# A change to a kernel

A Trainium2 kernel in Tile. Each change is traced through the code before it is run; then its result is given, and at the end why.

## The inputs

From the reference program:

~~~python
D_MODEL = 1024
BATCH = 1
SEQ = 128
DEPTH = 1
DEC_BATCH = 1
DEC_SEQ = 1024
PAST_LEN = 256
GRID_W = 64
N_HEADS_A = 4
HEAD_K = 128
HEAD_V = 128
D_A = N_HEADS_A * HEAD_V
CONV_K = 5
CHUNK = 64
N_GROUPS_B = 4
POOL_WINDOWS = (2, 4, 8, 16)
D_B = 512
GROUP_B = D_B // N_GROUPS_B
D_FF = 2816
N_MOD = 6
EPS = 1e-6
D_IN = 4 * D_A + 4 * N_HEADS_A + D_B + 2 * D_MODEL
kernel_name = "hybrid_deltanet_pool_diffusion_step"
_drawn_inputs = setup_inputs
def setup_inputs(seed: int = 0) -> dict:
    key = jax.random.key(seed)
    ks = jax.random.split(key, 24)
    f32 = jnp.float32
    def nrm(k, shape, scale):
        return jax.random.normal(k, shape, f32) * scale
    dt = jnp.exp(jax.random.uniform(ks[14], (DEPTH, 2, N_HEADS_A), f32, math.log(1e-3), math.log(1e-1)))
    return {
        'x_prompt': nrm(ks[0], (BATCH, SEQ, D_MODEL), 1.0),
        'x_sample': nrm(ks[1], (DEC_BATCH, DEC_SEQ, D_MODEL), 1.0),
        'state_delta': nrm(ks[2], (DEC_BATCH, DEPTH, 2, N_HEADS_A, HEAD_K, HEAD_V), HEAD_K ** -0.5),
        'c': nrm(ks[3], (DEC_BATCH, D_MODEL), 1.0),
        'c_ctx': nrm(ks[4], (D_MODEL,), 1.0),
        'w_mod': nrm(ks[5], (DEPTH, D_MODEL, N_MOD * D_MODEL), 0.5 * D_MODEL ** -0.5),
        'b_mod': nrm(ks[6], (DEPTH, N_MOD * D_MODEL), 0.01),
        'g_pre_mix': 1.0 + nrm(ks[7], (DEPTH, D_MODEL), 0.02),
        'g_post_mix': 1.0 + nrm(ks[8], (DEPTH, D_MODEL), 0.02),
        'g_pre_ffn': 1.0 + nrm(ks[9], (DEPTH, D_MODEL), 0.02),
        'g_post_ffn': 1.0 + nrm(ks[10], (DEPTH, D_MODEL), 0.02),
        'w_in': nrm(ks[11], (DEPTH, D_MODEL, D_IN), D_MODEL ** -0.5),
        'conv_w': nrm(ks[12], (DEPTH, CONV_K, 3 * D_A), CONV_K ** -0.5),
        'a_log': jnp.log(jax.random.uniform(ks[13], (DEPTH, 2, N_HEADS_A), f32, 1.0, 16.0)),
        'dt_bias': dt + jnp.log(-jnp.expm1(-dt)),
        'g_onorm': 1.0 + nrm(ks[15], (DEPTH, HEAD_V), 0.02),
        'w_a_proj': nrm(ks[16], (DEPTH, D_A, D_MODEL), D_A ** -0.5),
        'w_pool': nrm(ks[17], (DEPTH, N_GROUPS_B, GROUP_B, GROUP_B), GROUP_B ** -0.5),
        'pool_scale': 1.0 + nrm(ks[18], (DEPTH, D_B), 0.02),
        'w_b_proj': nrm(ks[19], (DEPTH, D_B, D_MODEL), D_B ** -0.5),
        'w_o': nrm(ks[20], (DEPTH, D_MODEL, D_MODEL), D_MODEL ** -0.5),
        'w_up': nrm(ks[21], (DEPTH, D_MODEL, 2 * D_FF), D_MODEL ** -0.5),
        'w_down': nrm(ks[22], (DEPTH, D_FF, D_MODEL), D_FF ** -0.5),
    }
def setup_inputs(seed=0):
    import zlib
    import numpy as np
    out = dict(_drawn_inputs(seed))
    spreads = {}
    factors = {'state_delta': 5.954,
     'b_mod': 2.935,
     'g_post_mix': 8.0,
     'g_pre_ffn': 22.248,
     'g_post_ffn': 32.565,
     'g_onorm': 37.376,
     'pool_scale': 25.844}
    for name, (base, spread) in spreads.items():
        noise = np.random.default_rng([zlib.crc32(name.encode()), seed]).standard_normal(out[name].shape)
        drawn = base * np.exp(spread * noise) if base else spread * noise
        out[name] = __import__('jax').numpy.asarray(drawn.astype(out[name].dtype))
    for name, factor in factors.items():
        out[name] = (out[name] * factor).astype(out[name].dtype)
    return out
~~~

## The kernel

This version passes the check below. Parts that the changes do not touch are left out, as marked.

~~~python
from collections import deque
from contextlib import ExitStack
import numpy as np
import concourse.bass as bass
import concourse.tile as tile
from concourse import mybir
from concourse._compat import with_exitstack
F32 = mybir.dt.float32
F32R = mybir.dt.float32r
AF = mybir.ActivationFunctionType
ALU = mybir.AluOpType
PSUM = bass.MemoryType.PSUM
DRAM = bass.MemoryType.DRAM
P = 128
D = 1024
T_CTX = 128
T_LAT = 1024
T = T_CTX + T_LAT
NT = T // P
CH = 384
NCH = T // CH
H = 4
NFF = 22
GRID_W = 64
GRID_H = T_LAT // GRID_W
WINDOWS = (2, 4, 8, 16)
SL = 1160
EPS = 1e-6
SCALE = 128.0 ** -0.5
F_TR, F_GK, F_D1, F_SUB, F_D2, F_M, F_S1, F_S2, F_S3 = 500, 500, 5500, 850, 5500, 1000, 300, 600, 400
OFF_QKV, OFF_Z, OFF_AB, OFF_U, OFF_GA, OFF_GB = 0, 1536, 2048, 2064, 2576, 3600
C_ID, C_SU, C_SL, C_NU, C_NL, C_SEL = [P * i for i in range(6)]
NCONST = C_SEL + 2
C_U, C_L, C_ONE = 0, P, 2 * P
def tokpos(t):
    return t if t < T_CTX else t + 2
# ... lines 37 to 48 left out
    def counts(n, w):
        t = np.arange(n)
        return np.clip(t + w - w // 2, 0, n) - np.clip(t - w // 2, 0, n)
# ... lines 52 to 62 left out
def hybrid_layer(ctx: ExitStack, tc: tile.TileContext, ins, outs, dbg=None):
    nc = tc.nc
    PE, DVE, ACT, POOL, SP = nc.tensor, nc.vector, nc.scalar, nc.gpsimd, nc.sync
    I = ins
    y_ctx, y_lat, new_state = outs
    const = ctx.enter_context(tc.tile_pool(name="const", bufs=1))
    slots = ctx.enter_context(tc.tile_pool(name="slots", bufs=33))
    wts = ctx.enter_context(tc.tile_pool(name="wts", bufs=2))
    tmp = ctx.enter_context(tc.tile_pool(name="tmp", bufs=4))
    ps = ctx.enter_context(tc.tile_pool(name="ps", bufs=3, space=PSUM))
    dram = ctx.enter_context(tc.tile_pool(name="dram", bufs=1, space=DRAM))
    uid = [0]
    def slot(dtype=F32, name="s"):
        uid[0] += 1
        return slots.tile([P, SL], dtype, tag="s", name=f"{name}{uid[0]}")
    def small(shape, tag, bufs=4, dtype=F32):
        uid[0] += 1
        return tmp.tile(shape, dtype, tag=tag, bufs=bufs, name=f"{tag}{uid[0]}")
    def psd(name="d"):
        uid[0] += 1
        return ps.tile([P, 512], F32, tag="d", bufs=5, name=f"{name}{uid[0]}")
    def psg(name="g"):
        uid[0] += 1
        return ps.tile([P, 512], F32, tag="g", bufs=3, name=f"{name}{uid[0]}")
    def v3(ap, a, b, o=0):
        return ap[:, o:o + a * b].rearrange("p (a b) -> p a b", b=b)
    def bc_mid(ap, n):
        return ap.rearrange("p (o n) -> p o n", o=1).to_broadcast([ap.shape[0], n, ap.shape[1]])
    def bc_last(ap, n):
        return ap.rearrange("p (n o) -> p n o", o=1).to_broadcast([ap.shape[0], ap.shape[1], n])
    wq = []
# ... lines 94 to 96 left out
    def w_load():
# ... lines 98 to 102 left out
        t = wts.tile([P, 1024], F32, tag="raw", bufs=2, name=f"wraw{i}")
# ... lines 104 to 109 left out
        SP.dma_start(out=v, in_=src)
        wraw[i] = (t, n)
    def w_split():
# ... lines 113 to 119 left out
        hi = wts.tile([P, 1024], F32R, tag="hi", bufs=2, name=f"whi{i}")
        lo = wts.tile([P, 1024], F32R, tag="lo", bufs=2, name=f"wlo{i}")
# ... lines 122 to 124 left out
    def w_get():
        i = wstate["used"]
        while wstate["split"] <= i:
            w_split()
        wstate["used"] += 1
        return wsplit.pop(i)
    def w_ahead():
        while wstate["split"] <= wstate["used"] and wstate["split"] < len(wq):
            w_split()
        while wstate["raw"] < wstate["split"] + 2 and wstate["raw"] < len(wq):
            w_load()
    def split(src, hi, lo):
        ACT.activation(out=hi, in_=src, func=AF.Copy)
        DVE.tensor_tensor(out=lo, in0=src, in1=hi.bitcast(F32), op=ALU.subtract)
    def split_scaled(src, scale, bias, hi, lo):
        n = src.shape[-1]
        ACT.activation(out=hi, in_=src, func=AF.Identity, scale=scale, bias=bias if bias is not None else 0.0)
        t = small([P, CH], "sp", 2)
        if bias is not None:
            DVE.tensor_scalar(out=t[:, 0:n], in0=src, scalar1=scale, scalar2=bias, op0=ALU.mult, op1=ALU.add)
        else:
            DVE.tensor_scalar(out=t[:, 0:n], in0=src, scalar1=scale, scalar2=None, op0=ALU.mult)
        POOL.tensor_tensor(out=lo, in0=t[:, 0:n], in1=hi.bitcast(F32), op=ALU.subtract)
# ... lines 148 to 153 left out
        DVE.reciprocal(out=r, in_=s)
        DVE.tensor_tensor(out=a, in0=r, in1=r, op=ALU.mult)
        DVE.tensor_tensor(out=a, in0=a, in1=x, op=ALU.mult)
        DVE.tensor_scalar(out=a, in0=a, scalar1=-0.5, scalar2=1.5, op0=ALU.mult, op1=ALU.add)
        DVE.tensor_tensor(out=y, in0=r, in1=a, op=ALU.mult)
# ... lines 159 to 163 left out
    def rstd_cols(ss, n):
        x = small([P, 16], "rsx", 2)[:, 0:n]
        DVE.tensor_scalar(out=x, in0=ss, scalar1=1.0 / D, scalar2=EPS, op0=ALU.mult, op1=ALU.add)
        return sqrt_cols(x, n, True)
    def sumsq(src, acc):
        j = slot(name="junk")
        n = src.shape[-1]
        ACT.activation(out=j[:, 0:n], in_=src, func=AF.Square, accum_out=acc)
    def dump(name, src):
        if dbg is not None and name in dbg:
            SP.dma_start(out=dbg[name], in_=src)
    with tc.manual_schedule():
        cst = const.tile([P, NCONST], F32, name="cst")
        ident = cst[:, C_ID:C_ID + P]
        SP.dma_start(out=cst, in_=I["consts"])
        crow = slot(name="crow")[0:16, 0:P]
        SP.dma_start(out=crow[0:8], in_=I["c_ctx"].rearrange("(k p) -> k p", p=P))
        SP.dma_start(out=crow[8:16], in_=I["c"][0].rearrange("(k p) -> k p", p=P))
# ... lines 182 to 184 left out
        def vload(name, src):
            nonlocal r
            n = src.shape[0]
            SP.dma_start(out=vrow[r:r + n], in_=src)
            vpos[name] = r
            r += n
# ... lines 191 to 197 left out
        SP.dma_start(out=crw, in_=I["conv_w"][0].rearrange("t (m p) -> (t m) p", p=P))
        mod_src = I["w_mod"][0]
        def mod_load(v, n):
            tiles = []
            for kp in range(4):
                t = slot(name="wm")
                c0 = v * D + n * 512
                SP.dma_start(out=t[:, 0:D].rearrange("p (k n) -> p k n", k=2),
                             in_=mod_src[2 * kp * P:(2 * kp + 2) * P, c0:c0 + 512].rearrange("(k p) n -> p k n", p=P))
                tiles.append(t)
            return tiles
        def x_src(t):
            return I["x_prompt"][0] if t == 0 else I["x_sample"][0][(t - 1) * P:t * P]
        def x_load(c):
            out = []
            for t in range(3 * c, 3 * c + 3):
                x = slot(name="x")
                SP.dma_start(out=x[:, 0:D], in_=x_src(t))
                out.append(x)
            return out
# ... lines 218 to 220 left out
        xt += [x_load(1), x_load(2)]
        w_in = I["w_in"][0].rearrange("(k p) n -> p k n", p=P)
        w_a = I["w_a_proj"][0].rearrange("(k p) n -> p k n", p=P)
        w_b = I["w_b_proj"][0].rearrange("(k p) n -> p k n", p=P)
        w_o = I["w_o"][0].rearrange("(k p) n -> p k n", p=P)
        w_up = I["w_up"][0].rearrange("(k p) n -> p k n", p=P)
        w_dn = I["w_down"][0]
        def wcol(src, off, nk, n=P):
            wq.append((src[:, :, off:off + n], (P, nk, n)))
        GORD = (3, 2, 1, 0)
        GAS = ((0, 1), (2, 3), (4, 5), (6, 7))
        for g in GORD:
            wcol(w_in, OFF_U + g * P, 8)
        wcol(w_in, OFF_AB, 8, 16)
        for j in range(3):
            wcol(w_in, OFF_QKV + j * 512, 8)
        wq.append((I["w_pool"][0].rearrange("g c d -> c g d"), (P, 4, P)))
        for m in range(8):
            wcol(w_in, OFF_GB + m * P, 8)
            wcol(w_b, m * P, 4)
        for h in range(H):
            if h + 1 < H:
                for j in range(3):
                    wcol(w_in, OFF_QKV + j * 512 + (h + 1) * P, 8)
            wcol(w_in, OFF_Z + h * P, 8)
            for m in GAS[h]:
                wcol(w_in, OFF_GA + m * P, 8)
        for m in range(8):
            wcol(w_a, m * P, 4)
        for c in range(NCH):
            for n in range(2):
                for kp in range(4):
                    wq.append((w_o[:, 2 * kp:2 * kp + 2, n * 512:(n + 1) * 512], (P, 2, 512)))
        PH = 2
        NPH = NFF // PH
        for ph in range(NPH):
            for j in range(PH):
                f = ph * PH + j
                wcol(w_up, f * P, 8)
                wcol(w_up, 2816 + f * P, 8)
            for n in range(2):
                wq.append((w_dn[ph * PH * P:(ph + 1) * PH * P, n * 512:(n + 1) * 512].rearrange("(j p) n -> p j n", p=P),
                           (P, PH, 512)))
        vcol = const.tile([P, nvec], F32, name="vcol")
        pt = psd("vt")
        PE.transpose(pt[:, 0:nvec], vrow[0:nvec], ident[0:nvec, 0:nvec])
        ACT.copy(out=vcol, in_=pt[:, 0:nvec])
        ccol = const.tile([P, 60], F32, name="ccol")
        pt = psd("ct")
        PE.transpose(pt[:, 0:60], crw, ident[0:60, 0:60])
        ACT.copy(out=ccol, in_=pt[:, 0:60])
        csil = slot(name="csil")[0:16, 0:P]
        ACT.activation(out=csil, in_=crow, func=AF.Silu)
        pt = psd("cs")
        PE.transpose(pt[:, 0:16], csil, ident[0:16, 0:16])
        cT = const.tile([P, 8, 32], F32, name="cT")
        POOL.memset(cT, 0.0)
        DVE.tensor_copy(out=cT[:, :, 0:2], in_=pt[:, 0:16].rearrange("p (c k) -> p k c", c=2))
        pad = [const.tile([P, 1158], F32, name=f"pad{i}") for i in range(2)]
        for t in pad:
            POOL.memset(t[:, 0:2], 0.0)
            POOL.memset(t[:, 130:132], 0.0)
            POOL.memset(t[:, 1156:1158], 0.0)
        pad_i = [0]
        def vc(name, i):
            return vcol[:, vpos[name] + i:vpos[name] + i + 1]
        def mod_half(part, n, tiles):
            if True:
                pm = psd("mod")
                for k in range(8):
                    g = 32 * (k % 4)
                    PE.matmul(pm[g:g + 32, :], cT[:, k, :], tiles[k // 2][:, (k % 2) * 512:(k % 2 + 1) * 512],
                              start=(k < 4), stop=(k >= 4), tile_position=(0, g))
                DVE.tensor_copy(out=part[:, n * 512:(n + 1) * 512], in_=pm)
        def mod_cols(v, part, out):
            pm = psd("modc")
            for k in range(8):
                PE.matmul(pm[:, 2 * k:2 * k + 2], part[:, k * P:(k + 1) * P], cst[:, C_SEL:C_SEL + 2],
                          start=True, stop=True)
            b = vcol[:, vpos["b_mod"] + 8 * v:vpos["b_mod"] + 8 * v + 8]
            DVE.tensor_tensor(out=out, in0=pm[:, 0:16].rearrange("p (k c) -> p c k", c=2),
                              in1=bc_mid(b, 2), op=ALU.add)
        grow_d = dram.tile([4, D], F32, name="grow_d")
        def mod_rows(v, part, g_name, slot_i):
            ga, gb = slot(name="gra")[0:2, 0:D], slot(name="grb")[0:2, 0:D]
            SP.dma_start(out=ga, in_=I["b_mod"][0:1, v * D:(v + 1) * D].to_broadcast([2, D]))
            SP.dma_start(out=gb, in_=I[g_name].to_broadcast([2, D]))
            for n in range(2):
                pm = psd("modr")
                PE.matmul(pm[0:2, :], cst[:, C_SEL:C_SEL + 2], part[:, n * 512:(n + 1) * 512], start=True, stop=True)
                cs = slice(n * 512, (n + 1) * 512)
                DVE.tensor_tensor(out=ga[:, cs], in0=pm[0:2, :], in1=ga[:, cs], op=ALU.add)
                DVE.tensor_tensor(out=ga[:, cs], in0=ga[:, cs], in1=gb[:, cs], op=ALU.mult)
            SP.dma_start(out=grow_d[2 * slot_i:2 * slot_i + 2, :], in_=ga)
        A1 = const.tile([P, 2, 8], F32, name="A1")
        B1 = const.tile([P, 2, 8], F32, name="B1")
        A2 = const.tile([P, 2, 8], F32, name="A2")
        B2 = const.tile([P, 2, 8], F32, name="B2")
        def make_A(A, gname):
            g = vcol[:, vpos[gname]:vpos[gname] + 8]
            DVE.tensor_scalar(out=A, in0=A, scalar1=1.0, scalar2=None, op0=ALU.add)
            DVE.tensor_tensor(out=A, in0=A, in1=bc_mid(g, 2), op=ALU.mult)
        stat = const.tile([P, 6, 16], F32, name="stat")
        def x_norm(c):
            for i in range(3):
                sumsq(xt[c][i][:, 0:D], stat[:, 0, 3 * c + i:3 * c + i + 1])
            rs = rstd_cols(stat[:, 0, 3 * c:3 * c + 3], 3)
            for i in range(3):
                DVE.tensor_scalar(out=xt[c][i][:, 0:D], in0=xt[c][i][:, 0:D], scalar1=rs[:, i:i + 1], scalar2=None,
                                  op0=ALU.mult)
        x_norm(0)
        for v, tiles, out in ((1, wm1, A1), (0, wm0, B1)):
# ... lines 333 to 340 left out
        def norm_steps(c, xs, A, B, dst):
            for k in range(8):
                pt = psd("xT")
                for i in range(3):
                    PE.transpose(pt[:, i * P:(i + 1) * P], xs[i][:, k * P:(k + 1) * P], ident)
                hi, lo = dst(k)
                for a, b, cond in ([(0, P, 0), (P, CH, 1)] if c == 0 else [(0, CH, 1)]):
                    split_scaled(pt[:, a:b], A[:, cond, k:k + 1], B[:, cond, k:k + 1], hi[:, a:b], lo[:, a:b])
                yield
        def norm_chunk(c, xs, A, B, dst, fill=None):
            for _ in norm_steps(c, xs, A, B, dst):
                if fill:
                    fill(500)
        bg = deque()
        def flush_bg():
            while bg:
                bg.popleft()()
        def gemm(nk, act, evac, m=P, w=None, chunks=range(NCH)):
            hi, lo = w or w_get()
            for c in chunks:
                pt = psg()
                o = pt[0:m, 0:CH]
                for k in range(nk):
                    a_hi, a_lo = act(k, c)
                    wh, wl = hi[:, k * m:(k + 1) * m], lo[:, k * m:(k + 1) * m]
                    PE.matmul(o, wh, a_hi, start=(k == 0), stop=False)
                    PE.matmul(o, wh, a_lo, start=False, stop=False)
                    PE.matmul(o, wl, a_hi, start=False, stop=(k == nk - 1))
                    if c == 0 and k == 1 and w is None:
                        w_ahead()
                    if bg:
                        bg.popleft()()
                    yield 490
                evac(c, o)
        def h_dst(c):
            cs = slice(c * CH, (c + 1) * CH)
            return lambda k: (h_hi[k][:, cs], h_lo[k][:, cs])
        def h_at(k, c):
            return h_hi[k][:, c * CH:(c + 1) * CH], h_lo[k][:, c * CH:(c + 1) * CH]
        def conv_task(dst, m):
            pb = pad[pad_i[0] % 2]
            pad_i[0] += 1
            def evac(c, o):
                if c == 0:
                    ACT.copy(out=pb[:, 2:130], in_=o[:, 0:128])
                    ACT.copy(out=pb[:, 132:388], in_=o[:, 128:384])
                else:
                    ACT.copy(out=pb[:, 4 + c * CH:4 + (c + 1) * CH], in_=o)
# ... lines 389 to 392 left out
            def tap(t):
                DVE.scalar_tensor_tensor(out=dst[:, 0:n], in0=pb[:, t:t + n], scalar=w[t], in1=dst[:, 0:n],
                                         op0=ALU.mult, op1=ALU.add)
            def tap_pool(t):
                x = slot(name="tap")
                POOL.tensor_scalar(out=x[:, 0:n], in0=pb[:, t:t + n], scalar1=w[t], scalar2=None, op0=ALU.mult)
                POOL.tensor_tensor(out=dst[:, 0:n], in0=dst[:, 0:n], in1=x[:, 0:n], op=ALU.add)
# ... lines 400 to 404 left out
        def silu_pending():
            while silus:
                t = silus.pop()
                ACT.activation(out=t[:, 0:1154], in_=t[:, 0:1154], func=AF.Silu)
# ... lines 409 to 425 left out
        def pool_group(g, u, eng, queue):
            w = WINDOWS[g]
            p = w // 2
            def q(f, **kw):
                queue.append(lambda: getattr(eng, f)(**kw))
# ... lines 431 to 435 left out
            def pads(v, lo, hi):
                queue.append(lambda: eng.memset(lo, 0.0))
                queue.append(lambda: eng.memset(hi, 0.0))
# ... lines 439 to 441 left out
            LW = GRID_W + w
# ... lines 443 to 449 left out
            LH = GRID_H + w
# ... lines 451 to 463 left out
        def pool_split(g):
            s = d_raw.pop(g)
            hi, lo = slot(F32R, "dh"), slot(F32R, "dl")
            split(s[:, 0:T], hi[:, 0:T], lo[:, 0:T])
            d_act[g] = (hi, lo)
        def u_task(g):
            u = slot(name="u")
            def evac(c, o):
                ACT.copy(out=u[:, c * CH:(c + 1) * CH], in_=o)
            yield from gemm(8, h_at, evac)
            if g == 3:
                now = deque()
                pool_group(g, u, POOL, now)
                while now:
                    now.popleft()()
            else:
                pool_group(g, u, DVE, bg)
        abt = []
        def ab_task():
            abt.append(slot(name="ab"))
            abs_ = abt[0][0:16]
            def evac(c, o):
                ACT.copy(out=abs_[:, c * CH:(c + 1) * CH], in_=o)
            yield from gemm(8, h_at, evac, m=16)
        gcol = {}
        gc_d = dram.tile([72, P], F32, name="gc_d")
        def gate_prep(fill):
# ... lines 491 to 494 left out
            dtb = const.tile([P, 8], F32, name="dtb")
            alg = const.tile([P, 8], F32, name="alg")
# ... lines 497 to 499 left out
            def col(name):
                t = const.tile([P, 72], F32, name=name)
                gcol[name] = t
                return t
            def w3(t):
                return t.rearrange("p (j c) -> p j c", c=NT)
            xa, ax, e, s2, q, t1 = (slot(name="gp") for _ in range(6))
            xa, ax, e, s2, q, t1 = (t[:, 0:72] for t in (xa, ax, e, s2, q, t1))
            beta = col("beta")
            fill(1500)
            DVE.tensor_tensor(out=w3(xa), in0=ab[:, 0:8, :], in1=bc_last(dtb, NT), op=ALU.add)
            ACT.activation(out=w3(beta), in_=ab[:, 8:16, :], func=AF.Sigmoid)
            DVE.scalar_tensor_tensor(out=ax, in0=xa, scalar=-1.0, in1=xa, op0=ALU.mult, op1=ALU.max)
            ACT.activation(out=e, in_=ax, func=AF.Exp, scale=-1.0)
            DVE.tensor_scalar(out=t1, in0=e, scalar1=2.0, scalar2=None, op0=ALU.add)
            DVE.reciprocal(out=q, in_=t1)
# ... lines 516 to 521 left out
            DVE.scalar_tensor_tensor(out=q, in0=q, scalar=1.0, in1=t1, op0=ALU.add, op1=ALU.mult)
            DVE.tensor_scalar(out=xa, in0=xa, scalar1=0.0, scalar2=None, op0=ALU.max)
            DVE.scalar_tensor_tensor(out=q, in0=q, scalar=2.0, in1=xa, op0=ALU.mult, op1=ALU.add)
            ACT.activation(out=alg, in_=alg, func=AF.Exp)
            DVE.tensor_scalar(out=alg, in0=alg, scalar1=-1.0, scalar2=None, op0=ALU.mult)
            DVE.tensor_tensor(out=w3(q), in0=w3(q), in1=bc_last(alg, NT), op=ALU.mult)
            fill(4000)
            pc = psd("gc")
            sums = slot(name="sums")
            SP.dma_start(out=sums[:, 0:3 * P], in_=I["sums"])
            PE.matmul(pc[:, 0:36], sums[:, C_U:C_U + P], q[:, 0:36], start=True, stop=True)
            PE.matmul(pc[:, 36:72], sums[:, C_L:C_L + P], q[:, 36:72], start=True, stop=True)
            PE.matmul(pc[:, 72:144], sums[:, C_ONE:C_ONE + P], q, start=True, stop=True)
            gc = xa
            DVE.tensor_copy(out=gc, in_=pc[:, 0:72])
            DVE.tensor_scalar(out=col("ngc"), in0=gc, scalar1=-1.0, scalar2=None, op0=ALU.mult)
            DVE.tensor_tensor(out=t1, in0=pc[:, 72:144], in1=gc, op=ALU.subtract)
            ACT.activation(out=col("egc"), in_=gc, func=AF.Exp)
            ACT.activation(out=col("edl"), in_=t1, func=AF.Exp)
            ACT.activation(out=col("egl"), in_=pc[:, 72:144], func=AF.Exp)
            DVE.tensor_scalar(out=col("negc"), in0=gcol["egc"], scalar1=-1.0, scalar2=None, op0=ALU.mult)
            fill(1500)
            pr = psd("gcT")
            PE.transpose(pr[0:72, 0:P], gc, ident)
            gr = slot(name="gr")
            DVE.tensor_copy(out=gr[0:72, 0:P], in_=pr[0:72, 0:P])
            SP.dma_start(out=gc_d, in_=gr[0:72, 0:P])
        ya_hi, ya_lo = [None] * 4, [None] * 4
        def ya_load(k):
            s = slot(name="yr")
            SP.dma_start(out=s[:, 0:T], in_=ya_d[k])
            ya_hi[k], ya_lo[k] = slot(F32R, "yah"), slot(F32R, "yal")
            bg.append(lambda: split(s[:, 0:T], ya_hi[k][:, 0:T], ya_lo[k][:, 0:T]))
        sw_d = dram.tile([2, NT, 4, 32, 32], F32, name="sw_d")
        sx_d = dram.tile([2, NT, 4, 32, 32], F32, name="sx_d")
        ya_d = dram.tile([H, P, T], F32, name="ya_d")
        mb_d = dram.tile([8, P, T], F32, name="mb_d")
        sg_d = dram.tile([8, P, T], F32, name="sg_d")
        xn_d = dram.tile([T, D], F32, name="xn_d")
        D_next = {}
        def decay(h):
            out = []
            for d in range(2):
                t = slot(name="D")
                o = (d * 4 + h) * NT
                SP.dma_start(
                    out=v3(t, NT, P),
                    in_=gc_d[o:o + NT].rearrange("(o c) n -> o c n", o=1).to_broadcast([P, NT, P]),
                )
                cm = C_NU if d == 0 else C_NL
                POOL.tensor_tensor(out=v3(t, NT, P), in0=v3(t, NT, P), in1=bc_mid(cst[:, cm:cm + P], NT), op=ALU.add)
                out.append(t)
            D_next[h] = out
        def decay_exp(h, d):
            t = D_next[h][d]
            for c in range(NT):
                o = (d * 4 + h) * NT + c
                ACT.activation(out=t[:, c * P:(c + 1) * P], in_=t[:, c * P:(c + 1) * P], func=AF.Exp,
                               bias=gcol["ngc"][:, o:o + 1])
        def delta_head(h, qC, kC, vC, fill, prev_final):
            def tk(t, c):
                o = tokpos(c * P)
                return t[:, o:o + P]
            def gcs(name, d, c=None):
                o = (d * 4 + h) * NT
                return gcol[name][:, o:o + NT] if c is None else gcol[name][:, o + c:o + c + 1]
            if h == 0:
                dump("q0", qC[:, 0:1154])
                dump("k0", kC[:, 0:1154])
                dump("v0", vC[:, 0:1154])
            IN = D_next[h]
            ssk = small([P, 16], "ssk", 2)
            ssq = small([P, 16], "ssq", 2)
            kT, vT = slot(name="kT"), slot(name="vT")
            for c in range(NT):
# ... lines 597 to 600 left out
                DVE.tensor_copy(out=kT[:, c * P:(c + 1) * P], in_=pt[:, 0:P])
                ACT.copy(out=vT[:, c * P:(c + 1) * P], in_=pt[:, P:2 * P])
                j1 = small([P, P], "jk", 2)
                ACT.activation(out=j1, in_=pt[:, 0:P], func=AF.Square, accum_out=ssk[:, c:c + 1])
                j2 = small([P, P], "jk", 2)
                ACT.activation(out=j2, in_=pt[:, 2 * P:3 * P], func=AF.Square, accum_out=ssq[:, c:c + 1])
                fill(F_TR)
            if h == 0:
                for d in range(2):
                    decay_exp(0, d)
            ske = small([P, 16], "ske", 2)[:, 0:NT]
            sqe = small([P, 16], "sqe", 2)[:, 0:NT]
            rk = small([P, 16], "rk", 2)[:, 0:NT]
            DVE.tensor_scalar(out=ske, in0=ssk[:, 0:NT], scalar1=EPS, scalar2=None, op0=ALU.add)
            DVE.tensor_scalar(out=sqe, in0=ssq[:, 0:NT], scalar1=EPS, scalar2=None, op0=ALU.add)
            DVE.reciprocal(out=rk, in_=ske)
            bp, bn, bl = [], [], []
            for d in range(2):
                b1 = small([P, 16], f"bp{d}", 2)[:, 0:NT]
                b2 = small([P, 16], f"bn{d}", 2)[:, 0:NT]
                b3 = small([P, 16], f"bl{d}", 2)[:, 0:NT]
                DVE.tensor_tensor(out=b1, in0=gcs("beta", d), in1=rk, op=ALU.mult)
# ... lines 623 to 627 left out
            W = [slot(name="W") for _ in range(2)]
# ... lines 629 to 640 left out
            WD = slot(name="WD")
# ... lines 642 to 648 left out
            WB, XB = slot(name="WB"), slot(name="XB")
# ... lines 650 to 668 left out
            X = [slot(name="X") for _ in range(2)]
# ... lines 670 to 673 left out
            XT = v3(XT64, NT, 64)
            POOL.memset(XT64[:, 0:NT * 64], 0.0)
            XS = slot(name="XS")
# ... lines 677 to 764 left out
            S = [None, None]
# ... lines 766 to 770 left out
            def late_o():
                while late:
                    late.pop(0)()
            def update_o(d, c, p4, p5):
                o = oa[:, c * P:(c + 1) * P]
                if c not in seen:
                    if p4 is None:
                        ACT.copy(out=o, in_=p5)
                    else:
                        ACT.activation(out=o, in_=p4, func=AF.Copy, scale=gcs("egc", d, c))
                        DVE.tensor_tensor(out=o, in0=p5, in1=o, op=ALU.add)
                else:
                    DVE.tensor_tensor(out=o, in0=p5, in1=o, op=ALU.add)
                    if p4 is not None:
                        u = small([P, P], "ou", 2)
                        ACT.activation(out=u, in_=p4, func=AF.Copy, scale=gcs("egc", d, c))
                        POOL.tensor_tensor(out=o, in0=o, in1=u, op=ALU.add)
                    j1 = small([P, P], "jk", 2)
                    ACT.activation(out=j1, in_=o, func=AF.Square, accum_out=sso[:, c:c + 1])
                seen.add(c)
            def step(cf, cb):
                cc = (cf, cb)
                first, last = cf == 0, cf == 8
                r, v1, v2 = [None] * 2, [None] * 2, [None] * 2
                def half(t, d):
                    return t[:, d * P:(d + 1) * P]
                p4 = None
                if not first:
                    p1, p4 = psd("p1"), psd("p4")
                    for d in range(2):
                        PE.matmul(half(p1, d), tk(kC, cc[d]), S[d], start=True, stop=True)
                    for d in range(2):
                        c = cc[d]
                        r[d] = small([P, P], "rr", 3)
                        DVE.scalar_tensor_tensor(out=r[d], in0=half(p1, d), scalar=gcs("negc", d, c),
                                                 in1=vT[:, c * P:(c + 1) * P], op0=ALU.mult, op1=ALU.add)
                    for d in range(2):
                        PE.matmul(half(p4, d), tk(qC, cc[d]), S[d], start=True, stop=True)
                    fill(F_S1)
                else:
                    r = [vT[:, 0:P]] * 2
                late_o()
                p2 = psd("p2")
                for d in range(2):
                    c = cc[d]
                    PE.matmul(half(p2, d), X[d][:, c * P:(c + 1) * P], r[d], start=True, stop=True)
                for d in range(2):
                    c = cc[d]
                    v1[d] = small([P, P], "v1", 3)
                    DVE.tensor_scalar(out=v1[d], in0=half(p2, d), scalar1=bp[d][:, c:c + 1], scalar2=None,
                                      op0=ALU.mult)
                    if not last:
                        v2[d] = small([P, P], "v2", 3)
                        ACT.activation(out=v2[d], in_=half(p2, d), func=AF.Copy, scale=bl[d][:, c:c + 1])
                fill(F_S2)
                if not last:
                    p3 = psd("p3")
                    for d in range(2):
                        c = cc[d]
                        PE.matmul(half(p3, d), kT[:, c * P:(c + 1) * P], v2[d], start=True, stop=True)
                    for d in range(2):
                        if first:
                            so = small([P, P], "so", 1)
                            DVE.tensor_copy(out=so, in_=half(p3, d))
                            SP.dma_start(out=new_state[0, 0, d, h], in_=so)
                        else:
                            sn = small([P, P], "S", 4)
                            DVE.scalar_tensor_tensor(out=sn, in0=S[d], scalar=gcs("egl", d, cc[d]), in1=half(p3, d),
                                                     op0=ALU.mult, op1=ALU.add)
                            S[d] = sn
                p5 = psd("p5")
                for d in range(2):
                    c = cc[d]
                    PE.matmul(half(p5, d), IN[d][:, c * P:(c + 1) * P], v1[d], start=True, stop=True)
                for d in range(2):
                    late.append(lambda d=d, c=cc[d], a=half(p4, d) if p4 is not None else None, b=half(p5, d):
                                update_o(d, c, a, b))
                fill(F_S3)
            step(0, 0)
            if h + 1 < H:
                decay(h + 1)
            for t in range(8):
                step(1 + t, 8 - t)
                if h == H - 1 and t in (1, 3, 5):
                    ya_load(t // 2)
                if h + 1 < H and t in (2, 5):
                    decay_exp(h + 1, t // 4)
            late_o()
            if h == 0:
                dump("oa", oa[:, 0:T])
            def final():
                ms = small([P, 16], "ms", 2)[:, 0:NT]
                DVE.tensor_tensor(out=ms, in0=nq, in1=nq, op=ALU.mult)
                DVE.tensor_tensor(out=ms, in0=ms, in1=sso[:, 0:NT], op=ALU.mult)
                DVE.tensor_scalar(out=ms, in0=ms, scalar1=1.0 / P, scalar2=EPS, op0=ALU.mult, op1=ALU.add)
                ro = sqrt_cols(ms, NT, True)
                DVE.tensor_tensor(out=ro, in0=ro, in1=nq, op=ALU.mult)
                POOL.tensor_tensor(out=v3(oa, NT, P), in0=v3(oa, NT, P), in1=bc_last(ro, P), op=ALU.mult)
                yield
                ya = slot(name="ya")
                if h == H - 1:
                    ya_hi[h], ya_lo[h] = slot(F32R, "yah"), slot(F32R, "yal")
                for c in range(NCH):
                    pt = psd("oT")
                    for i in range(3):
                        t = 3 * c + i
                        PE.transpose(pt[:, i * P:(i + 1) * P], oa[:, t * P:(t + 1) * P], ident)
                    DVE.scalar_tensor_tensor(out=ya[:, c * CH:(c + 1) * CH], in0=pt[:, 0:CH], scalar=vc("g_onorm", 0),
                                             in1=zC[h][:, c * CH:(c + 1) * CH], op0=ALU.mult, op1=ALU.mult)
                    if h == H - 1:
                        cs = slice(c * CH, (c + 1) * CH)
                        split(ya[:, cs], ya_hi[h][:, cs], ya_lo[h][:, cs])
                    fill(500)
                if h < H - 1:
                    SP.dma_start(out=ya_d[h], in_=ya[:, 0:T])
                dump(f"ya{h}", ya[:, 0:T])
            return final()
        def run(g):
            for _ in g:
                pass
        qkvC = {}
        zC = {}
        def qkv_tasks(h):
            ts = [slot(name="qkv") for _ in range(3)]
            qkvC[h] = ts
            for j in range(3):
                yield from conv_task(ts[j], j * 4 + h)
        def z_task(h):
            z = slot(name="z")
            zC[h] = z
            def evac(c, o):
                ACT.activation(out=z[:, c * CH:(c + 1) * CH], in_=o, func=AF.Silu)
            yield from gemm(8, h_at, evac)
        def pool_proj():
            while len(d_act) < 3:
# ... lines 906 to 909 left out
            for g in (2, 1, 0, 3):
# ... lines 911 to 913 left out
                for c in range(NCH):
                    cs = slice(c * CH, (c + 1) * CH)
                    pt = psg()
                    wh, wl = hi[:, g * P:(g + 1) * P], lo[:, g * P:(g + 1) * P]
                    PE.matmul(pt[:, 0:CH], wh, dh[:, cs], start=True, stop=False)
                    PE.matmul(pt[:, 0:CH], wh, dl[:, cs], start=False, stop=False)
                    PE.matmul(pt[:, 0:CH], wl, dh[:, cs], start=False, stop=True)
                    split_scaled(pt[:, 0:CH], vc("pool_scale", g), None, yh[:, cs], yl[:, cs])
                    yield 490
        def yb_at(k, c):
            return yb_hi[k][:, c * CH:(c + 1) * CH], yb_lo[k][:, c * CH:(c + 1) * CH]
        def gb_task(m):
            sg = slot(name="sg")
            def evac1(c, o):
                ACT.activation(out=sg[:, c * CH:(c + 1) * CH], in_=o, func=AF.Sigmoid)
            def evac2(c, o):
                cs = slice(c * CH, (c + 1) * CH)
                DVE.tensor_tensor(out=sg[:, cs], in0=o, in1=sg[:, cs], op=ALU.mult)
            yield from gemm(8, h_at, evac1)
            yield from gemm(4, yb_at, evac2)
            SP.dma_start(out=mb_d[m], in_=sg[:, 0:T])
            dump(f"mb{m}", sg[:, 0:T])
        def ga_task(m):
            s = slot(name="sga")
            def evac(c, o):
                ACT.activation(out=s[:, c * CH:(c + 1) * CH], in_=o, func=AF.Sigmoid)
            yield from gemm(8, h_at, evac)
            SP.dma_start(out=sg_d[m], in_=s[:, 0:T])
        def mod_tasks():
            for i, v in enumerate((2, 4, 3, 5)):
                part = slot(name="part")
                for n in range(2):
                    tiles = mod_load(v, n)
                    yield from gb_task(2 * i + n)
                    mod_half(part, n, tiles)
                    yield 1900
                if v == 2:
                    mod_rows(2, part, "g_post_mix", 0)
                elif v == 4:
                    mod_cols(4, part, A2)
                    make_A(A2, "g_pre_ffn")
                elif v == 3:
                    mod_cols(3, part, B2)
                else:
                    mod_rows(5, part, "g_post_ffn", 1)
                yield 2500
        def mark(name):
            done.add(name)
            return
            yield
        done = set()
        def gemm_stream():
            for g in GORD:
                yield from u_task(g)
            yield from ab_task()
            yield from mark("ab")
            yield from qkv_tasks(0)
            yield from pool_proj()
            yield from mod_tasks()
            yield from mark("gb")
            for h in range(H):
                if h + 1 < H:
                    yield from qkv_tasks(h + 1)
                    yield from mark(f"qkv{h + 1}")
                yield from z_task(h)
                yield from mark(f"z{h}")
                for m in GAS[h]:
                    yield from ga_task(m)
            yield from mark("end")
        stream = gemm_stream()
        debt = [0.0]
        stopped = [None]
        def fill(ns):
            debt[0] += ns
            while debt[0] > 0 and "end" not in done:
                if stopped[0] in done:
                    debt[0] = 0.0
                    return
                x = next(stream, None)
                if x is None:
                    break
                debt[0] -= x
        def until(name):
            while name not in done:
                next(stream, None)
# ... lines 999 to 1007 left out
        decay(0)
        lo_eng[0] = POOL
        yb_hi = yb_lo = None
        final = iter(())
# ... lines 1012 to 1022 left out
        def ya_at(k, c):
            return ya_hi[k][:, c * CH:(c + 1) * CH], ya_lo[k][:, c * CH:(c + 1) * CH]
# ... lines 1025 to 1027 left out
        def pa_load(m):
            if m < 8:
                mb_t[m], sg_t[m] = slot(name="mbl"), slot(name="sgl")
                SP.dma_start(out=mb_t[m][:, 0:T], in_=mb_d[m])
                SP.dma_start(out=sg_t[m][:, 0:T], in_=sg_d[m])
        def pa_task(m):
            mb, sg = mb_t.pop(m), sg_t.pop(m)
            def evac(c, o):
                cs = slice(c * CH, (c + 1) * CH)
                ks = slice((m % 3) * CH, (m % 3 + 1) * CH)
                if m % 3 == 0:
                    mh[c][m // 3], ml[c][m // 3] = slot(F32R, "mh"), slot(F32R, "ml")
                DVE.tensor_tensor(out=sg[:, cs], in0=o, in1=sg[:, cs], op=ALU.mult)
                POOL.tensor_tensor(out=mb[:, cs], in0=sg[:, cs], in1=mb[:, cs], op=ALU.add)
                bg.append(lambda: split(mb[:, cs], mh[c][m // 3][:, ks], ml[c][m // 3][:, ks]))
            yield from gemm(4, ya_at, evac)
# ... lines 1044 to 1109 left out
            def dst(k):
                cs = slice((k % 3) * CH, (k % 3 + 1) * CH)
                return h2h[c][k // 3][:, cs], h2l[c][k // 3][:, cs]
            for _ in norm_steps(c, og, A2, B2, dst):
                yield 800
        def weave(main, other):
            for t in other:
                while t > 0:
                    x = next(main, None)
                    if x is None:
                        break
                    t -= x
            for _ in main:
                pass
# ... lines 1124 to 1126 left out
        def h2_at(k, c):
            cs = slice((k % 3) * CH, (k % 3 + 1) * CH)
            return h2h[c][k // 3][:, cs], h2l[c][k // 3][:, cs]
        acc_t = [None] * NT
        def up_tile(ff):
            sg = slot(name="sgu")
            fh, fl = slot(F32R, "fh"), slot(F32R, "fl")
            ff.append((fh, fl))
            def evac1(c, o):
                ACT.activation(out=sg[:, c * CH:(c + 1) * CH], in_=o, func=AF.Silu)
            def evac2(c, o):
                cs = slice(c * CH, (c + 1) * CH)
                DVE.tensor_tensor(out=sg[:, cs], in0=o, in1=sg[:, cs], op=ALU.mult)
                ACT.activation(out=fh[:, cs], in_=sg[:, cs], func=AF.Copy)
                POOL.tensor_tensor(out=fl[:, cs], in0=sg[:, cs], in1=fh[:, cs].bitcast(F32), op=ALU.subtract)
            return evac1, evac2
# ... lines 1143 to 1175 left out
        def fin_a(t):
            fin_x[t] = slot(name="xn")
            SP.dma_start(out=fin_x[t][:, 0:D], in_=xn_d[t * P:(t + 1) * P])
            sumsq(acc_t[t][:, 0:D], stat[:, 3, t:t + 1])
        def fin_b(t):
            fin_r[t] = rstd_cols(stat[:, 3, t:t + 1], 1)
        def fin_c(t):
            a, xr = acc_t[t], fin_x.pop(t)
            dst = y_ctx[0] if t == 0 else y_lat[0][(t - 1) * P:t * P]
            DVE.scalar_tensor_tensor(out=a[:, 0:D], in0=a[:, 0:D], scalar=fin_r.pop(t)[:, 0:1],
                                     in1=G2[0 if t == 0 else 1][:, 0:D], op0=ALU.mult, op1=ALU.mult)
            eng = POOL if t % 2 else DVE
            eng.tensor_tensor(out=a[:, 0:D], in0=a[:, 0:D], in1=xr[:, 0:D], op=ALU.add)
            SP.dma_start(out=dst, in_=a[:, 0:D])
# ... lines 1190 to 1221 left out
_INS = ["x_prompt", "x_sample", "state_delta", "c", "c_ctx", "w_mod", "b_mod", "g_pre_mix", "g_post_mix", "g_pre_ffn",
        "g_post_ffn", "w_in", "conv_w", "a_log", "dt_bias", "g_onorm", "w_a_proj", "w_pool", "pool_scale", "w_b_proj",
        "w_o", "w_up", "w_down"]
_OUTS = [((1, 128, 1024), "float32"), ((1, 1024, 1024), "float32"), ((1, 1, 2, 4, 128, 128), "float32")]
def kernel(**inputs):
# ... lines 1227 to 1232 left out
    for name, a in data.items():
        arrays[f"in_{name}_dram"] = a
        ins[name] = nc.dram_tensor(f"in_{name}_dram", a.shape, mybir.dt.from_np(a.dtype), kind="ExternalInput").ap()
    for i, (shape, dtype) in enumerate(_OUTS):
        dt = mybir.dt.from_np(np.dtype(dtype))
        outs.append(nc.dram_tensor(f"out_{i}_dram", shape, dt, kind="ExternalOutput").ap())
# ... lines 1239 to 1243 left out
~~~

## The check

Each version is built for the chip and then run in the instruction-level simulator with its race detector on. The run must end, and the outputs must be finite and agree with the reference within bounds. A version can fail by a data race, a semaphore race, a deadlock, NaN or inf, wrong values, a read of memory that it has not written, or a refusal by the build. The simulator fills memory that was never written with NaN and refuses most reads of bytes that still belong to an earlier tile. Tile gives a tile its slot at its first write; tiles of one tag take their slots in the order in which the code first writes them, while other ready work may be reordered; a deadlock over slots is found when the kernel is built. The race detector takes semaphore waits and drains, with what follows from them, as order. Queue order serves between TensorE's matmuls and transposes, except in the row-tile case below; on another engine it does not order a compute instruction's write after an earlier compute instruction's read, whatever the distance. It also counts as data races, when nothing orders them, two engines on one PSUM bank and 32-partition quadrant, reads included; two matmuls from different row tiles of one tiling mode into one bank and quadrant; and two Pool instructions in which different Q7 cores both read or both write the same 16 partitions, the cores being counted from each operand's start partition. A wait on an engine's compute instruction covers its earlier compute instructions. Most reads of SBUF or PSUM bytes last written under another tensor's name are refused, padding included.

## Change 1, to the kernel above

~~~diff
--- before.py
+++ after.py
@@ -228,7 +228,8 @@
         def wcol(src, off, nk, n=P):
             wq.append((src[:, :, off:off + n], (P, nk, n)))
         GORD = (3, 2, 1, 0)
-        GAS = ((0, 1), (2, 3), (4, 5), (6, 7))
+        gates = [(kind, m) for m in range(8) for kind in "ba"]
+        GATES = (gates[0:3], gates[3:6], gates[6:10], gates[10:16])
         for g in GORD:
             wcol(w_in, OFF_U + g * P, 8)
         wcol(w_in, OFF_AB, 8, 16)
@@ -236,15 +237,14 @@
             wcol(w_in, OFF_QKV + j * 512, 8)
         wq.append((I["w_pool"][0].rearrange("g c d -> c g d"), (P, 4, P)))
         for m in range(8):
-            wcol(w_in, OFF_GB + m * P, 8)
             wcol(w_b, m * P, 4)
         for h in range(H):
             if h + 1 < H:
                 for j in range(3):
                     wcol(w_in, OFF_QKV + j * 512 + (h + 1) * P, 8)
             wcol(w_in, OFF_Z + h * P, 8)
-            for m in GAS[h]:
-                wcol(w_in, OFF_GA + m * P, 8)
+            for kind, m in GATES[h]:
+                wcol(w_in, (OFF_GA if kind == "a" else OFF_GB) + m * P, 8)
         for m in range(8):
             wcol(w_a, m * P, 4)
         for c in range(NCH):
@@ -532,9 +532,8 @@
             PE.matmul(pc[:, 0:36], sums[:, C_U:C_U + P], q[:, 0:36], start=True, stop=True)
             PE.matmul(pc[:, 36:72], sums[:, C_L:C_L + P], q[:, 36:72], start=True, stop=True)
             PE.matmul(pc[:, 72:144], sums[:, C_ONE:C_ONE + P], q, start=True, stop=True)
-            gc = xa
+            gc = col("gc")
             DVE.tensor_copy(out=gc, in_=pc[:, 0:72])
-            DVE.tensor_scalar(out=col("ngc"), in0=gc, scalar1=-1.0, scalar2=None, op0=ALU.mult)
             DVE.tensor_tensor(out=t1, in0=pc[:, 72:144], in1=gc, op=ALU.subtract)
             ACT.activation(out=col("egc"), in_=gc, func=AF.Exp)
             ACT.activation(out=col("edl"), in_=t1, func=AF.Exp)
@@ -569,15 +568,14 @@
                     in_=gc_d[o:o + NT].rearrange("(o c) n -> o c n", o=1).to_broadcast([P, NT, P]),
                 )
                 cm = C_NU if d == 0 else C_NL
+                POOL.tensor_tensor(out=v3(t, NT, P), in0=v3(t, NT, P), in1=bc_last(gcol["gc"][:, o:o + NT], P),
+                                   op=ALU.subtract)
                 POOL.tensor_tensor(out=v3(t, NT, P), in0=v3(t, NT, P), in1=bc_mid(cst[:, cm:cm + P], NT), op=ALU.add)
                 out.append(t)
             D_next[h] = out
         def decay_exp(h, d):
             t = D_next[h][d]
-            for c in range(NT):
-                o = (d * 4 + h) * NT + c
-                ACT.activation(out=t[:, c * P:(c + 1) * P], in_=t[:, c * P:(c + 1) * P], func=AF.Exp,
-                               bias=gcol["ngc"][:, o:o + 1])
+            ACT.activation(out=t[:, 0:T], in_=t[:, 0:T], func=AF.Exp)
         def delta_head(h, qC, kC, vC, fill, prev_final):
             def tk(t, c):
                 o = tokpos(c * P)
@@ -816,12 +814,14 @@
                     PE.matmul(half(p2, d), X[d][:, c * P:(c + 1) * P], r[d], start=True, stop=True)
                 for d in range(2):
                     c = cc[d]
-                    v1[d] = small([P, P], "v1", 3)
-                    DVE.tensor_scalar(out=v1[d], in0=half(p2, d), scalar1=bp[d][:, c:c + 1], scalar2=None,
-                                      op0=ALU.mult)
                     if not last:
                         v2[d] = small([P, P], "v2", 3)
-                        ACT.activation(out=v2[d], in_=half(p2, d), func=AF.Copy, scale=bl[d][:, c:c + 1])
+                        DVE.tensor_scalar(out=v2[d], in0=half(p2, d), scalar1=bl[d][:, c:c + 1], scalar2=None,
+                                          op0=ALU.mult)
+                for d in range(2):
+                    c = cc[d]
+                    v1[d] = small([P, P], "v1", 3)
+                    ACT.activation(out=v1[d], in_=half(p2, d), func=AF.Copy, scale=bp[d][:, c:c + 1])
                 fill(F_S2)
                 if not last:
                     p3 = psd("p3")
@@ -922,17 +922,22 @@
                     yield 490
         def yb_at(k, c):
             return yb_hi[k][:, c * CH:(c + 1) * CH], yb_lo[k][:, c * CH:(c + 1) * CH]
+        def yb_task(m):
+            t = slot(name="sg")
+            def evac(c, o):
+                ACT.copy(out=t[:, c * CH:(c + 1) * CH], in_=o)
+            yield from gemm(4, yb_at, evac)
+            SP.dma_start(out=mb_d[m], in_=t[:, 0:T])
         def gb_task(m):
-            sg = slot(name="sg")
-            def evac1(c, o):
-                ACT.activation(out=sg[:, c * CH:(c + 1) * CH], in_=o, func=AF.Sigmoid)
-            def evac2(c, o):
+            t = slot(name="sg")
+            SP.dma_start(out=t[:, 0:T], in_=mb_d[m])
+            def evac(c, o):
                 cs = slice(c * CH, (c + 1) * CH)
-                DVE.tensor_tensor(out=sg[:, cs], in0=o, in1=sg[:, cs], op=ALU.mult)
-            yield from gemm(8, h_at, evac1)
-            yield from gemm(4, yb_at, evac2)
-            SP.dma_start(out=mb_d[m], in_=sg[:, 0:T])
-            dump(f"mb{m}", sg[:, 0:T])
+                ACT.activation(out=o, in_=o, func=AF.Sigmoid)
+                DVE.tensor_tensor(out=t[:, cs], in0=o, in1=t[:, cs], op=ALU.mult)
+            yield from gemm(8, h_at, evac)
+            SP.dma_start(out=mb_d[m], in_=t[:, 0:T])
+            dump(f"mb{m}", t[:, 0:T])
         def ga_task(m):
             s = slot(name="sga")
             def evac(c, o):
@@ -944,7 +949,7 @@
                 part = slot(name="part")
                 for n in range(2):
                     tiles = mod_load(v, n)
-                    yield from gb_task(2 * i + n)
+                    yield from yb_task(2 * i + n)
                     mod_half(part, n, tiles)
                     yield 1900
                 if v == 2:
@@ -977,8 +982,8 @@
                     yield from mark(f"qkv{h + 1}")
                 yield from z_task(h)
                 yield from mark(f"z{h}")
-                for m in GAS[h]:
-                    yield from ga_task(m)
+                for kind, m in GATES[h]:
+                    yield from (ga_task if kind == "a" else gb_task)(m)
             yield from mark("end")
         stream = gemm_stream()
         debt = [0.0]
~~~

### Trace

1. The hunks, in the diff's order.
 - `GAS` becomes `gates`/`GATES`, 16 (kind, m) pairs cut into 3, 3, 4 and 6.
 - The weight queue `wq` loses `OFF_GB` from the `w_b` loop and gains it in the per-head loop.
 - In `gate_prep`, `gc` moves from slot tile `xa` to const tile `col("gc")`, and `ngc` goes.
 - `decay` gains a Pool subtract with a broadcast column. `decay_exp` becomes one ACT Exp over 1152 columns.
 - In `step`, `v2` moves to DVE and `v1` to ACT. Both still read bank `p2`, with tags `v1` and `v2`.
 - `gb_task` splits into `yb_task` (writes `mb_d[m]`) and `gb_task` (reads it back, runs Sigmoid in place in PSUM, multiplies, rewrites `mb_d[m]`).
 - `mod_tasks` and `gemm_stream` call the new tasks.

2. Does weight order still match consumption order? `gates` is b0, a0, b1, a1, ..., b7, a7. The slices are [b0 a0 b1], [a1 b2 a2], [b3 a3 b4 a4] and [b5 a5 b6 a6 b7 a7], which is 3+3+4+6 = 16 with nothing dropped.
 The queue holds `w_pool`, then w_b for m = 0..7, then per head qkv(h+1), z(h), gates(h). The stream runs `pool_proj`, then `yb_task(2 * i + n)` for i = 0..3 and n = 0..1, which is 0..7 in order, each one `gemm(4, yb_at, ...)` on one (P, 4, P) weight.
 Then it runs qkv(h+1), z(h) and the same `GATES[h]`. Each gate is one `gemm(8, h_at, ...)` on a (P, 8, P) weight, and the a/b choice of offset matches the choice of task. At h = 3 there is no qkv, in both places. The order agrees.

3. Who writes `mb_d[m]` before each read? `yb_task(m)` fills all 1152 columns of `t` in three evacs of 384 and stores it. All eight yb tasks come before `mark("gb")`, and every gate comes after. `gb_task` loads `t` in full, multiplies each third, then stores.
 The Trainium skill's DMA page warns that two DMAs on one queue are not ordered and that a wait on the first one's completion is needed. `mb_d` is a Tile DRAM tile, so store, load and second store are accesses that Tile tracks and guards with waits. The second store also depends on DVE products of the loaded data. Nothing is left unordered.

4. Could `pa_load(m)` fetch the yb value before the gate is applied? `pa_load` reads both `mb_d[m]` and `sg_d[m]`. Its calls are left out, but its definition follows the head loop, and `pa_task` takes w_a weights by `w_get`, which stand behind all gate weights in `wq`. In `GATES`, b(m) precedes a(m), so a load issued after `sg_d[m]` is written also follows the gated `mb_d[m]`. Printed lines show no earlier call.

5. Is `ACT.activation(out=o, in_=o, func=AF.Sigmoid)` legal? `o` is fp32 in one PSUM bank, `pt[0:128, 0:384]`. The Trainium skill's PSUM page allows ScalarE to read PSUM and to write it with 4-byte dtypes. It also says such writes leave has_written alone, and the next group in that slot opens with `start=(k == 0)`, so no stale sum enters.
 The following DVE product has one PSUM input (`o`) and one SBUF input (`t`), within the one-PSUM-input limit. ACT then DVE on one bank is a true dependence through `o`, so a wait stands between them, and the slot's next matmul waits for its release. The value is sigmoid(gate) times yb, as before.

6. Does `gc` under its new name have a writer before every read? `DVE.tensor_copy(out=gc, in_=pc[:, 0:72])` writes all 72 columns. After it come the `t1` subtract, the `egc` Exp, the transpose and the `decay` reads. `negc` comes from `gcol["egc"]`, unaffected. `ngc` was 288 bytes per partition and `gc` is 288, so const does not grow. The name `gc` differs from `gc_d` and from the numbered PSUM names. The only printed reader of `ngc` was `decay_exp`, which drops it.

7. Is the decay value the same? `t[p, c, n]` loads gc(o+c) at token n. Before, it became exp(t + mask - gc[p, o+c]); now the subtract comes first, then the mask, then Exp. Where the mask is zero the result is identical. Where it masks, the three addends are the same, so any mask that drove the old sum to zero does so now; the mask's value is in a left-out line, but the sum is unchanged.
 The index `o = (d * 4 + h) * NT` is the old per-c base; for d=1, h=3 it is 63, and 63:72 stays inside 72. `bc_last` gives [128, 9, 128], matching `v3(t, NT, P)`. `t[:, 0:T]` is 9·128 = 1152 columns, all loaded.

8. Are the two neighbouring Pool operations safe? Both start at partition 0 over 128 partitions, so each Q7 core works on its own 16 partitions in both. All operands are SBUF. The broadcast column comes from DVE long before, and Tile adds the wait for DMA-written `t`. The ACT Exp follows the second Pool write through a tracked dependence.

9. Does the v1/v2 swap race on `p2`? DVE reads halves 0 and 1 with `bl`, then ACT reads both with `bp`. These are two engines in one bank, where the skill counts read against read as a collision. Tile serialises same-bank pairs of two engines, and the earlier code had the alternating DVE/ACT form needing the same guard. `bp` and `bl` are [P, 1] scalars legal on either engine. At the last step only `v1` is written and `p3` is skipped; at the first, `r` is `vT`. `v2` is written before `p3` and `v1` before `p5`.
 For slots, tags `v1` and `v2` have 3 buffers each. A new `v1` waits only for an earlier step's p5 matmul, already issued before it.

10. Could the 33 `s` slots lock? `yb_task` holds one slot, as the old `gb_task` did, beside four `wm` tiles and `part`. A gate task holds one slot whichever kind it is. The b kind takes it a little earlier, at its load, and the tasks run one after another. `yb_hi` and `yb_lo` are used only before `gb`, as before.
 The extra gates shift where the stream stands inside a head, so qkv(h+1) with its three slots may overlap other phases. The peak depends on left-out lines of `delta_head` and the stop marks, so the total cannot be formed. Nothing printed raises the number held at once.

11. Weighing: no certain fault was found. The riskiest new access is the read-back of `mb_d[m]`, closed by Tile's dependence on the `yb_task` store to the same DRAM tile. The residual risk is a slot deadlock from the shifted stream. The forecast is that the version passes.

Verdict before the run: it passes the check (chance of passing: 83 in 100).

### Result

The version deadlocked.

~~~text
DeadlockException: Deadlock detected!
Tile yal1251_7488 (needed by I-7503, InstTensorTensor from kernel.py::138) is waiting for a slot of tag 's' of pool 'slots' (bufs=33); all of that tag's slots are held by D916_5762, D917_5766, X1124_6871, X1125_6872, hh49_261, hh50_262, hh51_263, hh52_264, hh53_265, hh54_266, hh55_267, hh56_268, hl57_269, hl58_270, hl59_271, hl60_272, hl61_273, hl62_274, hl63_275, hl64_276, kT1045_6269, oa1144_7159, qkv875_5344, qkv876_5345, sg1180_7267, vT1046_6270, yah1187_7285, yah1216_7385, yah1250_7487, yal1188_7286, yal1217_7386, yr1249_7485, z1133_6940.
If the tiles on a line above must be live at the same time, raise bufs= for their tag or give some of them another tag.
  line 1244, in kernel: with tile.TileContext(nc) as tc:
~~~

## Trying a fix

The message lists 33 holders: sixteen hh/hl, two each of D, X, qkv and yal, three yah, and kT, vT, oa, z1133, sg1180, yr1249. The 34th, yal1251, is the low half of the third `ya_load`, called at `t == 5` of head 3. Its split needs yr1249, yah1250 and yal1251 together. `GATES[3]` now has six gates where `GAS[3]` had two, so the stream still runs during the scan: hh/hl stay live, sg1180 is mid-gate, and its k-steps pop the split from `bg`. D, X, kT and both qkv last until the final step. One repair is to keep these three tiles out of the scan. After the loop eight scan tiles have had their last use; emptying `GATES[3]` would instead load earlier heads, whose peaks rest on left-out lines.

~~~diff
--- before.py
+++ after.py
@@ -852,9 +852,11 @@
             for t in range(8):
                 step(1 + t, 8 - t)
-                if h == H - 1 and t in (1, 3, 5):
+                if h == H - 1 and t in (1, 3):
                     ya_load(t // 2)
                 if h + 1 < H and t in (2, 5):
                     decay_exp(h + 1, t // 4)
             late_o()
+            if h == H - 1:
+                ya_load(2)
             if h == 0:
                 dump("oa", oa[:, 0:T])
~~~

Without yr1249 and yah1250 the scan holds 31 slots, or 32 with the second load's `yr` tile. After the loop eight are free, so 23 or 24 plus the three tiles of `ya_load(2)` fit, and so do the three of `final`. Head 3's remaining gates should pop the deferred split. The risk is a later peak: hh/hl now outlive the scan, and left-out lines may prefetch beside them or read `ya_hi[2]` early. A pass is somewhat more likely than not. Chance of passing: 66 in 100.

The patched version passed the check.

The run confirms that the slots suffice once the third load leaves the scan. It shows neither the 31 or 32 slots nor a pop of the split by head 3's gates, and the patched version was not run on a chip. The patch cures the fault and keeps the whole change, but gives up `ya_load(2)`'s overlap with the last two steps. "last until the final step" is false for `kT`: `p3`, under `if not last`, last reads it in `step(7, 2)`.

## Why change 1 failed

The rule, from the check's Tile description and the message: a tile gets its slot at its first write and, when all 33 of the tag are held, waits there until one is released. When the releases all lie behind that write, the build finds a deadlock.

Before the change `GAS[3]` held two gates, so the stream had likely ended before the third `ya_load`, and the sixteen `h_hi`/`h_lo` tiles were free.

On a chip. The build stops while the instructions are being ordered, so no program exists and nothing reaches a chip.

The trace in hindsight. Step 10 went wrong. It said "A gate task holds one slot whichever kind it is", which is true, and "Nothing printed raises the number held at once", which is false. It counted slots per task and never asked how long `h_hi`/`h_lo` stay alive, though six gates in head 3 now read them. It also said that the total cannot be formed.

Printed code nearly forms it: 16 for `h_hi`/`h_lo`, then 2 `IN`, 2 `X`, `kT`, `vT`, `qC`, `kC`, `oa`, `zC[h]` and one gate tile make 27. Three calls of `ya_load` add nine; even with two `yr` released that is 34 against `bufs=33`. A gate's gemm counts 3·8·490 = 11760 ns of fill against 1300 per step, so one gate can span the four steps from t = 2 to t = 5.

Step 10 never visited `ya_load`. Step 11 did name a slot deadlock from the shifted stream as the residual risk, without following it.

To carry over. When work is moved later in an interleaved stream, recount the shared-tag slots with the moved work's inputs still alive at each later allocation point, here the `ya_load` calls inside the last head's step loop.
